# A change to a kernel

A Trainium2 kernel in Tile for eight cores. Each change is traced through the code before it is run; then its result is given, and at the end why.

## The inputs

From the reference program:

~~~python
D_MODEL = 1024
BATCH = 1
SEQ = 1024
DEPTH = 1
CHUNK = 64
LEFT_CHUNKS = 8
BAND = (LEFT_CHUNKS + 1) * CHUNK
HEAD_DIM = 64
A_HEADS = 8
A_WIDTH = A_HEADS * HEAD_DIM
REL_CLIP = 256
B_HEADS = 4
B_QK_WIDTH = B_HEADS * 2 * HEAD_DIM
B_V_WIDTH = B_HEADS * 2 * HEAD_DIM
ROPE_THETA = 500000.0
ROT_DIM = HEAD_DIM // 4
D_FF = 2816
Q_BLOCK = 128
EPS = 1e-6
NEG = -1e30
IN_SIZES = (A_WIDTH, A_WIDTH, A_WIDTH, B_QK_WIDTH, B_QK_WIDTH, B_V_WIDTH, D_MODEL, D_MODEL)
IN_WIDTH = sum(IN_SIZES)
IN_SPLITS = np.cumsum(IN_SIZES)[:-1].tolist()
kernel_name = 'hybrid_chunk_diff_macaron'
_first_inputs = setup_float32
_narrow_inputs = setup_float32
~~~

The reference program's inputs, by name, type and shape, before any split over the cores:

~~~text
x: bfloat16 [1, 1024, 1024]
g_ffn1: bfloat16 [1, 1024]
w_ffn1_gu: bfloat16 [1, 1024, 5632]
w_ffn1_down: bfloat16 [1, 2816, 1024]
g_mix: bfloat16 [1, 1024]
w_in: bfloat16 [1, 1024, 5120]
qn_a: bfloat16 [1, 64]
kn_a: bfloat16 [1, 64]
rel_bias: bfloat16 [1, 513, 8]
qn_b: bfloat16 [1, 64]
kn_b: bfloat16 [1, 64]
lambda_q1: bfloat16 [1, 64]
lambda_k1: bfloat16 [1, 64]
lambda_q2: bfloat16 [1, 64]
lambda_k2: bfloat16 [1, 64]
g_subln: bfloat16 [1, 128]
w_up_a: bfloat16 [1, 512, 1024]
w_up_b: bfloat16 [1, 512, 1024]
w_out: bfloat16 [1, 1024, 1024]
g_ffn2: bfloat16 [1, 1024]
w_ffn2_gu: bfloat16 [1, 1024, 5632]
w_ffn2_down: bfloat16 [1, 2816, 1024]
g_final: bfloat16 [1, 1024]
~~~

## The kernel

This version passes the check below.

~~~python
import math
from contextlib import ExitStack
import numpy as np
import concourse.bass as bass
from concourse import mybir
DT = mybir.dt
AF = mybir.ActivationFunctionType
ALU = mybir.AluOpType
AX = mybir.AxisListType
F32, F32R, BF16 = DT.float32, DT.float32r, DT.bfloat16
GROUPS = [list(range(8))]
ALL = ("core_a", "core_b", "hbm")
EPS = 1e-6
NEG = -1e30
D = 1024
FF = 352
MT = [(0, 128), (128, 128), (256, 96)]
def input_shard_spec():
    return {
        "w_ffn1_down": (None, ALL, None),
        "w_ffn2_down": (None, ALL, None),
        "rel_bias": (None, None, ALL),
    }
def _constants():
    ident = np.eye(128, dtype=np.float32)
    block = np.kron(np.eye(2, dtype=np.float32), np.ones((64, 64), np.float32))
    comb = np.tile(np.eye(64, dtype=np.float32), (2, 2))
    ones = np.ones((128, 128), np.float32)
    rot = np.zeros((128, 128), np.float32)
    for i in range(8):
        rot[64 + 8 + i, 64 + i] = -1.0
        rot[64 + i, 64 + 8 + i] = 1.0
    mats = np.concatenate([ident, block, comb, ones, rot], axis=1)
    pos = np.arange(1024, dtype=np.float32)
    inv = (np.float32(500000.0) ** (-np.arange(0, 16, 2, dtype=np.float32) / np.float32(16))).astype(np.float32)
    ang = pos[:, None] * inv[None, :]
    cos = np.ones((128, 1024), np.float32)
    sin = np.zeros((128, 1024), np.float32)
    for i in range(16):
        cos[64 + i] = np.cos(ang[:, i % 8])
        sin[64 + i] = np.sin(ang[:, i % 8])
    return mats, np.concatenate([cos, sin], axis=1)
def kernel(tc, ins, outs):
    nc = tc.nc
    with ExitStack() as es:
        _body(tc, nc, ins, outs[0], es)
def _body(tc, nc, ins, out, es):
    V, S, G, T, SP = nc.vector, nc.scalar, nc.gpsimd, nc.tensor, nc.sync
    pid = nc.partition_id()
    mats_np, cs_np = _constants()
    mats_d = nc.inline_tensor(mats_np, name="k_mats")
    cs_d = nc.inline_tensor(cs_np, name="k_cs")
    sb = es.enter_context(tc.sbuf_pool(name="sb", bufs=1))
    ps = es.enter_context(tc.psum_pool(name="ps", bufs=1))
    dr = es.enter_context(tc.tile_pool(name="dr", bufs=1, space=bass.MemoryType.DRAM))
    x_d = ins["x"][0]
    def ps_pair(name):
        return ps.tile([128, 1024], F32, name=name, tag="sc", bufs=2)
    def ps_acc(name):
        return ps.tile([128, 512], F32, name=name, tag="acc", bufs=2)
    def ps_tp(shape, dtype, name):
        return ps.tile(shape, dtype, name=name, tag="tp", bufs=2)
    mats = sb.tile([128, 5 * 128], F32, name="mats")
    SP.dma_start(out=mats[:], in_=mats_d[:, :])
    ident = mats[:, 0:128]
    comb = mats[:, 256:384]
    ones = mats[:, 384:512]
    identb = sb.tile([128, 128], BF16, name="identb")
    V.tensor_copy(identb[:], ident)
    xts = {}
    def load_x(t):
        xt = sb.tile([128, 1024], BF16, name="xt", tag="xt", bufs=4)
        SP.dma_start(out=xt[:], in_=x_d[t * 128 : (t + 1) * 128, :])
        xts[t] = xt
    def col(src, n, name):
        b = sb.tile([128, n], BF16, name=name + "_b")
        SP.dma_start(out=b[:], in_=src.rearrange("(k p) -> p k", p=128))
        f = sb.tile([128, n], F32, name=name)
        V.tensor_copy(f[:], b[:])
        return f
    g1 = col(ins["g_ffn1"][0], 8, "g1")
    for t in range(4):
        load_x(t)
    wgu1 = sb.tile([128, 8, 2 * FF], F32R, name="wgu1", tag="slot1")
    def gu_cols(w, k, half):
        return w[0][k * 128 : (k + 1) * 128, bass.ds(pid * FF + half * 8 * FF, FF)]
    for k in range(8):
        st = sb.tile([128, 2, FF], BF16, name="stg", tag="stg", bufs=3)
        for half in range(2):
            SP.dma_start(out=st[:, half, :], in_=gu_cols(ins["w_ffn1_gu"], k, half))
        V.tensor_scalar(
            wgu1[:, k, :], st[:].rearrange("p a b -> p (a b)"), g1[:, k : k + 1], None, ALU.mult
        )
    for t in range(4, 8):
        load_x(t)
    wdn1 = sb.tile([128, 3, 1024], F32R, name="wdn1", tag="slot2")
    for m, (o, n) in enumerate(MT):
        st = sb.tile([128, 1024], BF16, name="stgd", tag="stg", bufs=3)
        SP.dma_start(out=st[:n, :], in_=ins["w_ffn1_down"][0][o : o + n, :])
        G.tensor_copy(wdn1[:n, m, :], st[:n, :])
    xo = sb.tile([128, 2, 512], BF16, name="xo")
    xv = x_d.rearrange("(c t r q) (h d) -> c t r q h d", c=2, t=4, r=8, h=2)
    for c in range(2):
        for h in range(2):
            for t in range(4):
                p0 = h * 64 + t * 16
                SP.dma_start(
                    out=xo[p0 : p0 + 16, c, :],
                    in_=x_d[bass.ds(pid * 16 + (c * 512 + t * 128), 16), h * 512 : (h + 1) * 512],
                )
    w_in = ins["w_in"][0]
    wq = sb.tile([128, 8, 256], F32R, name="wq", tag="slot3")
    wv = sb.tile([128, 8, 192], BF16, name="wv")
    pv = pid // 2
    segs = [
        (0, pid * 64, 64),
        (64, pid * 64 + 1536, 64),
        (128, pid * 64 + 512, 64),
        (192, pid * 64 + 2048, 64),
        (256, pid * 64 + 1024, 64),
        (320, pv * 128 + 2560, 128),
    ]
    for k2 in range(4):
        st = sb.tile([128, 2, 448], BF16, name="stgq", tag="stg", bufs=3)
        for d0, start, n in segs:
            SP.dma_start(
                out=st[:, :, d0 : d0 + n],
                in_=w_in[k2 * 256 : (k2 + 1) * 256, bass.ds(start, n)].rearrange("(k p) n -> p k n", p=128),
            )
        G.tensor_copy(wq[:, 2 * k2 : 2 * k2 + 2, :], st[:, :, 0:256])
        V.tensor_copy(wv[:, 2 * k2 : 2 * k2 + 2, :], st[:, :, 256:448])
    cs = sb.tile([128, 2, 1024], F32, name="cs", tag="slot4")
    SP.dma_start(out=cs[:].rearrange("p a b -> p (a b)"), in_=cs_d[:, :])
    blockr = sb.tile([128, 128], F32R, name="blockr")
    V.tensor_copy(blockr[:], mats[:, 128:256])
    rotr = sb.tile([128, 128], F32R, name="rotr")
    V.tensor_copy(rotr[:], mats[:, 512:640])
    def gain2(a, b, name, mul):
        t = sb.tile([128, 1], BF16, name=name + "_b")
        SP.dma_start(out=t[0:64, :], in_=a.rearrange("(p o) -> p o", o=1))
        SP.dma_start(out=t[64:128, :], in_=b.rearrange("(p o) -> p o", o=1))
        f = sb.tile([128, 1], F32, name=name)
        V.tensor_scalar(f[:], t[:], float(mul), None, ALU.mult)
        return f
    gq = gain2(ins["qn_a"][0], ins["qn_b"][0], "gq", 1.0)
    gk = gain2(ins["kn_a"][0], ins["kn_b"][0], "gk", 8.0)
    gmix = col(ins["g_mix"][0], 8, "gmix")
    gffn2 = col(ins["g_ffn2"][0], 8, "gffn2")
    gsub_b = sb.tile([128, 1], BF16, name="gsub_b")
    SP.dma_start(out=gsub_b[:], in_=ins["g_subln"][0].rearrange("(p o) -> p o", o=1))
    gsub = sb.tile([128, 1], F32, name="gsub")
    V.tensor_scalar(gsub[:], gsub_b[:], 0.8 * math.sqrt(128.0), None, ALU.mult)
    gfin = sb.tile([128, 512], BF16, name="gfin")
    for h in range(2):
        SP.dma_start(
            out=gfin[h * 64 : (h + 1) * 64, :],
            in_=ins["g_final"][:, h * 512 : (h + 1) * 512].to_broadcast([64, 512]),
        )
    V.tensor_scalar(gfin[:], gfin[:], 32.0, None, ALU.mult)
    lam4 = sb.tile([64, 4, 64], BF16, name="lam4")
    for i, n in enumerate(("lambda_q1", "lambda_k1", "lambda_q2", "lambda_k2")):
        SP.dma_start(out=lam4[:, i, :], in_=ins[n][:, :].to_broadcast([64, 64]))
    lpr = sb.tile([64, 2, 64], F32, name="lpr")
    V.tensor_tensor(lpr[:], lam4[:, 0::2, :], lam4[:, 1::2, :], ALU.mult)
    lsum = sb.tile([64, 2], F32, name="lsum")
    V.tensor_reduce(lsum[:], lpr[:], AX.X, ALU.add)
    lexp = sb.tile([64, 2], F32, name="lexp")
    S.activation(lexp[:], lsum[:], AF.Exp)
    neglam = sb.tile([64, 1], F32, name="neglam")
    V.tensor_tensor(neglam[:], lexp[:, 1:2], lexp[:, 0:1], ALU.subtract)
    V.tensor_scalar(neglam[:], neglam[:], 0.2, None, ALU.subtract)
    erev = dr.tile([1, 768], BF16, name="erev")
    rb = sb.tile([1, 513], BF16, name="rb", tag="ost", bufs=3)
    SP.dma_start(out=rb[:], in_=ins["rel_bias"][0].rearrange("a b -> b a"))
    er = sb.tile([1, 768], BF16, name="er", tag="biasb")
    V.tensor_copy(er[:, 0:384], rb[:, 129:513])
    V.tensor_copy(er[:, 384:768], rb[:, 512:513].to_broadcast([1, 384]))
    SP.dma_start(out=erev[:, :], in_=er[:])
    biasb = sb.tile([128, 640], BF16, name="biasb", tag="biasb")
    e0 = erev[:, 0:768]
    SP.dma_start(out=biasb[:], in_=bass.AP(e0.tensor, e0.offset, [[1, 128], [1, 640]]))
    bias = sb.tile([128, 640], F32, name="bias")
    bv = biasb[:, :]
    V.tensor_copy(bias[:], bass.AP(bv.tensor, bv.offset + 639, [list(bv.ap[0]), [-1, 640]]))
    V.memset(bias[0:64, 576:640], NEG)
    V.memset(bias[64:128, 0:64], NEG)
    half = sb.tile([128, 4], F32, name="half")
    V.memset(half[:], -0.5)
    eps64 = sb.tile([128, 1], F32, name="eps64")
    V.memset(eps64[:], 64 * EPS)
    def rstd(out_ap, ss_ap, n):
        V.tensor_scalar(out_ap, ss_ap, n * EPS, None, ALU.add)
        G.tensor_tensor(out_ap, out_ap, half[: out_ap.shape[0], : out_ap.shape[1]], ALU.pow)
    def ffn1_prep(c):
        xT = sb.tile([128, 8, 512], F32R, name="xT", tag="big16", bufs=2)
        rbc = sb.tile([128, 512], F32, name="rbc", tag="rt", bufs=2)
        pr = ps_acc("pr")
        for t in range(4):
            xt = xts[4 * c + t]
            pt = ps_tp([128, 8, 128], BF16, "pt")
            for k in range(8):
                T.transpose(pt[:, k, :], xt[:, k * 128 : (k + 1) * 128], identb[:])
            dst = xT[:, :, t * 128 : (t + 1) * 128]
            if t % 2 == 0:
                V.tensor_copy(dst, pt[:])
            else:
                S.activation(dst, pt[:], AF.Copy)
        for t in range(4):
            xt = xts[4 * c + t]
            junk = sb.tile([128, 1024], BF16, name="junk", tag="junk")
            ss = sb.tile([128, 1], F32, name="ss", tag="ss", bufs=2)
            S.activation(junk[:], xt[:], AF.Square, accum_out=ss[:])
            rstd(ss[:], ss[:], D)
            dg = sb.tile([128, 128], F32, name="dg", tag="dg", bufs=2)
            V.tensor_scalar(dg[:], ident, ss[:], 32.0, ALU.mult, ALU.mult)
            T.matmul(pr[:, t * 128 : (t + 1) * 128], lhsT=ones, rhs=dg[:], start=True, stop=True)
        V.tensor_copy(rbc[:], pr[:])
        return xT, rbc
    def gate_up(wgu, rhs, outv, dtype, rbc):
        mids = []
        for m, (o, n) in enumerate(MT):
            pp = ps_pair("pgu")
            for k in range(8):
                for half in range(2):
                    T.matmul(
                        outv(pp[:n, half * 512 : (half + 1) * 512]),
                        lhsT=wgu[:, k, half * FF + o : half * FF + o + n],
                        rhs=rhs(k),
                        start=(k == 0),
                        stop=(k == 7),
                    )
            th = sb.tile([128, 512], F32, name="th", tag="th", bufs=2)
            if rbc is not None:
                gp = sb.tile([128, 512], F32, name="gp", tag="gp", bufs=2)
                V.tensor_tensor(gp[:n], pp[:n, 0:512], rbc[:n], ALU.mult)
                gs = gp[:n]
            else:
                gs = pp[:n, 0:512]
            us = pp[:n, 512:1024]
            S.activation(th[:n], gs, AF.Tanh, scale=0.5)
            V.scalar_tensor_tensor(th[:n], th[:n], 1.0, gs, ALU.add, ALU.mult)
            if rbc is not None:
                G.tensor_tensor(th[:n], th[:n], rbc[:n], ALU.mult)
            mid = sb.tile([128, 512], dtype, name="mid", tag="mid", bufs=5)
            V.tensor_tensor(mid[:n], th[:n], us, ALU.mult)
            mids.append(mid)
        return mids
    def down_rs(wdn, mid, dtype, own):
        for h in range(2):
            part = sb.tile([128, 4, 512], dtype, name="part", tag="part", bufs=2)
            for t in range(4):
                pd = ps_acc("pd")
                for m, (o, n) in enumerate(MT):
                    T.matmul(
                        pd[:],
                        lhsT=mid[m][:n, t * 128 : (t + 1) * 128],
                        rhs=wdn[:n, m, h * 512 : (h + 1) * 512],
                        start=(m == 0),
                        stop=(m == 2),
                    )
                if t % 2 == 0:
                    S.activation(part[:, t, :], pd[:], AF.Copy)
                else:
                    V.tensor_copy(part[:, t, :], pd[:])
            dst = own[h * 64 : (h + 1) * 64, :]
            with tc.collective(
                replica_groups=GROUPS, shared_outs=[dst], shared_ins=[part[:]], sems=1
            ) as cc:
                (s,) = cc.sems
                inc = cc.remote_dma_broadcast_einops(
                    dst, part[:], remote_sem=s, reduce="R (S q) t d -> S (t q) d", op=ALU.add
                )
                cc.wait_inc(s, inc, acquire=[dst], acquire_for_writing=[part[:]])
    def all_gather(dst, src):
        with tc.collective(replica_groups=GROUPS, shared_outs=[dst], sems=1) as cc:
            (s,) = cc.sems
            inc = cc.remote_dma_broadcast_einops(dst, src, remote_sem=s, repeat="R p f -> S p R f")
            cc.wait_inc(s, inc, acquire=[dst])
    def own_rstd(xa):
        junk = sb.tile([128, 512], BF16, name="junk2", tag="junk")
        ss = sb.tile([128, 1], F32, name="ss2", tag="ss", bufs=2)
        S.activation(junk[:], xa, AF.Square, accum_out=ss[:])
        pc = ps_tp([128, 1], F32, "pc")
        T.matmul(pc[:], lhsT=comb, rhs=ss[:], start=True, stop=True)
        r = sb.tile([128, 1], F32, name="rr", tag="rr", bufs=2)
        rstd(r[:], pc[:], D)
        return r
    def norm_T(xa, gain, outs_):
        r = own_rstd(xa)
        hn = sb.tile([128, 512], F32, name="hn", tag="hn")
        V.tensor_scalar(hn[:], xa, r[:], 32.0, ALU.mult, ALU.mult)
        pt = ps_tp([128, 4, 128], F32, "pth")
        for j in range(4):
            T.transpose(pt[:, j, :], hn[:, j * 128 : (j + 1) * 128], ident)
        for o in outs_:
            for h in range(2):
                V.tensor_tensor(
                    o[:, h * 4 : (h + 1) * 4, :],
                    pt[:, :, h * 64 : (h + 1) * 64],
                    gain[:, h * 4 : (h + 1) * 4].unsqueeze(2).to_broadcast([128, 4, 64]),
                    ALU.mult,
                )
    x1 = [sb.tile([128, 512], F32, name=f"x1_{c}") for c in range(2)]
    own, x2 = x1, x1
    h2b = sb.tile([128, 8, 128], BF16, name="h2b")
    hall = [None, None]
    flat = lambda a: a
    def ffn1_gu(c, prep):
        xT, rbc = prep
        return gate_up(wgu1, lambda k: xT[:, k, :], flat, F32R, rbc)
    def own1(c):
        V.scalar_tensor_tensor(x1[c][:], own[c][:], 0.25, xo[:, c, :], ALU.mult, ALU.add)
        h2 = sb.tile([128, 8, 64], F32R, name="h2", tag="h2")
        norm_T(x1[c][:], gmix, [h2, h2b[:, :, c * 64 : (c + 1) * 64]])
        hall[c] = sb.tile([128, 8, 512], F32R, name="hall", tag="big16", bufs=2)
        all_gather(hall[c][:], h2[:].rearrange("p k j -> p (k j)"))
    T1 = [sb.tile([128, 512], F32R, name=f"T1_{c}", tag="rt", bufs=2) for c in range(2)]
    T2 = sb.tile([128, 1024], F32R, name="T2")
    vt = sb.tile([128, 8, 192], BF16, name="vt")
    def hview(hl, k):
        return hl[:, :, k * 64 : (k + 1) * 64].rearrange("p r (t q) -> p t r q", t=4)
    def hout(a):
        return a.rearrange("p (t r q) -> p t r q", t=4, r=8)
    def qkv(c):
        hl = hall[c]
        cosv = cs[:, 0, c * 512 : (c + 1) * 512]
        sinv = cs[:, 1, c * 512 : (c + 1) * 512]
        for i, (gain, dst) in enumerate(((gq, T1[c][:]), (gk, T2[:, c * 512 : (c + 1) * 512]))):
            pq = ps_acc("pq")
            for k in range(8):
                T.matmul(
                    hout(pq[:]), lhsT=wq[:, k, i * 128 : (i + 1) * 128], rhs=hview(hl, k), start=(k == 0), stop=(k == 7)
                )
            sq = sb.tile([128, 512], F32R, name="sq", tag="th", bufs=2)
            S.activation(sq[:], pq[:], AF.Square)
            pss = ps_tp([128, 512], F32, "pss")
            T.matmul(pss[:], lhsT=blockr[:], rhs=sq[:], start=True, stop=True)
            rs = sb.tile([128, 512], F32, name="rs", tag="gp", bufs=2)
            S.activation(rs[:], pss[:], AF.Ln, bias=eps64[:])
            S.activation(rs[:], rs[:], AF.Exp, scale=-0.5)
            qn = sb.tile([128, 512], F32R, name="qn", tag="qn")
            V.scalar_tensor_tensor(qn[:], pq[:], gain[:], rs[:], ALU.mult, ALU.mult)
            prt = ps_tp([128, 512], F32, "prt")
            T.matmul(prt[:], lhsT=rotr[:], rhs=qn[:], start=True, stop=True)
            qc = sb.tile([128, 512], F32, name="qc", tag="th", bufs=2)
            V.tensor_tensor(qc[:], qn[:], cosv, ALU.mult)
            rsn = sb.tile([128, 512], F32, name="rsn", tag="gp", bufs=2)
            V.tensor_tensor(rsn[:], prt[:], sinv, ALU.mult)
            V.tensor_tensor(dst, qc[:], rsn[:], ALU.add)
        hv = sb.tile([128, 8, 512], BF16, name="hv", tag="part", bufs=2)
        for k in range(8):
            G.tensor_copy(hout(hv[:, k, :]), hview(hl, k))
        for t in range(4):
            pvv = ps_tp([128, 192], F32, "pvv")
            for k in range(8):
                T.matmul(
                    pvv[:],
                    lhsT=hv[:, k, t * 128 : (t + 1) * 128],
                    rhs=wv[:, k, :],
                    start=(k == 0),
                    stop=(k == 7),
                )
            S.activation(vt[:, c * 4 + t, :], pvv[:], AF.Copy)
    rc = [None, None]
    def attention(c):
        ost = sb.tile([128, 4, 192], BF16, name="ost", tag="ost", bufs=3)
        for bl in range(4):
            b = 4 * c + bl
            for typ in range(2):
                k0 = max(0, b - 4) if typ == 0 else 0
                n = b - k0 + 1
                W = n * 128
                rows = slice(0, 64) if typ == 0 else slice(64, 128)
                psc = ps_pair("psc")
                for j in range(0, W, 512):
                    w = min(512, W - j)
                    T.matmul(
                        psc[:, j : j + w],
                        lhsT=T1[c][rows, bl * 128 : (bl + 1) * 128],
                        rhs=T2[rows, k0 * 128 + j : k0 * 128 + j + w],
                        start=True,
                        stop=True,
                    )
                nmx = sb.tile([128, 1], F32, name="nmx", tag="nmx", bufs=4)
                rsum = sb.tile([128, 1], F32, name="rsum", tag="rsum", bufs=4)
                p = sb.tile([128, 1024], BF16, name="p", tag="xt", bufs=4)
                if typ == 0:
                    sA = sb.tile([128, 640], F32, name="sA", tag="sA")
                    V.tensor_tensor(sA[:, :W], psc[:, :W], bias[:, 640 - W :], ALU.add)
                    V.tensor_reduce(nmx[:], sA[:, :W], AX.X, ALU.max, negate=True)
                    src = sA
                else:
                    V.memset(psc[0:64, W - 64 : W], NEG)
                    V.tensor_reduce(nmx[:], psc[:, :W], AX.X, ALU.max, negate=True)
                    src = psc
                S.activation(p[:, :W], src[:, :W], AF.Exp, bias=nmx[:], accum_out=rsum[:])
                ppt = ps_tp([128, 8, 128], BF16, "ppt")
                for j in range(n):
                    T.transpose(ppt[:, j, :], p[:, j * 128 : (j + 1) * 128], identb[:])
                pT = sb.tile([128, 8, 128], BF16, name="pT", tag="xt", bufs=4)
                if typ == 0:
                    V.tensor_copy(pT[:, :n, :], ppt[:, :n, :])
                else:
                    S.activation(pT[:, :n, :], ppt[:, :n, :], AF.Copy)
                dv = slice(0, 64) if typ == 0 else slice(64, 192)
                nv = dv.stop - dv.start
                po = ps_acc("po")
                for j in range(n):
                    T.matmul(
                        po[:, :nv], lhsT=pT[:, j, :], rhs=vt[:, k0 + j, dv], start=(j == 0), stop=(j == n - 1)
                    )
                rin = sb.tile([128, 1], F32, name="rin", tag="rin", bufs=4)
                V.reciprocal(rin[:], rsum[:])
                V.tensor_scalar(ost[:, bl, dv], po[:, :nv], rin[:], None, ALU.mult)
        rc[c] = sb.tile([64, 8, 192], BF16, name="rc", tag="stg", bufs=3)
        with tc.collective(replica_groups=GROUPS, shared_outs=[rc[c][:]], sems=1) as cc:
            (s,) = cc.sems
            inc = cc.remote_dma_broadcast_einops(
                rc[c][:], ost[:], remote_sem=s, rearrange="R (S q) t d -> S (t q) R d"
            )
            cc.wait_inc(s, inc, acquire=[rc[c][:]])
    wup = sb.tile([128, 8, 1024], BF16, name="wup", tag="slot1")
    wout = sb.tile([128, 8, 1024], BF16, name="wout", tag="slot2")
    hall3 = [None, None]
    def load_late():
        SP.dma_start(out=wup[:, 0:4, :], in_=ins["w_up_a"][0].rearrange("(k p) n -> p k n", p=128))
        SP.dma_start(out=wup[:, 4:8, :], in_=ins["w_up_b"][0].rearrange("(k p) n -> p k n", p=128))
        SP.dma_start(out=wout[:], in_=ins["w_out"][0].rearrange("(k p) n -> p k n", p=128))
    tg = sb.tile([128, 16, 128], DT.float16, name="tg")
    wgs = []
    def load_gate(i):
        w = sb.tile([128, 8, 256], BF16, name="wg", tag="wg", bufs=2)
        SP.dma_start(
            out=w[:], in_=w_in[:, 3072 + i * 256 : 3072 + (i + 1) * 256].rearrange("(k p) n -> p k n", p=128)
        )
        wgs.append(w)
    def gates(i):
        w = wgs[i]
        pg = ps_acc("pg")
        for m in range(2):
            for k in range(8):
                T.matmul(
                    pg[:, m * 128 : (m + 1) * 128],
                    lhsT=w[:, k, m * 128 : (m + 1) * 128],
                    rhs=h2b[:, k, :],
                    start=(k == 0),
                    stop=(k == 7),
                )
        S.activation(tg[:, 2 * i : 2 * i + 2, :].rearrange("p a b -> p (a b)"), pg[:, 0:256], AF.Tanh, scale=0.5)
    def mix(c):
        r_ = rc[c]
        ob = sb.tile([64, 4, 128], F32, name="ob", tag="hn")
        V.scalar_tensor_tensor(ob[:], r_[:, 1::2, 64:192], neglam[:], r_[:, 0::2, 64:192], ALU.mult, ALU.add)
        sq = sb.tile([64, 4, 128], F32, name="obsq", tag="th", bufs=2)
        S.activation(sq[:], ob[:], AF.Square)
        ss = sb.tile([64, 4], F32, name="obss", tag="ss", bufs=2)
        V.tensor_reduce(ss[:], sq[:], AX.X, ALU.add)
        rstd(ss[:], ss[:], 128)
        obn = sb.tile([64, 4, 128], BF16, name="obn", tag="junk")
        V.tensor_tensor(obn[:], ob[:], ss[:].unsqueeze(2).to_broadcast([64, 4, 128]), ALU.mult)
        oac = sb.tile([64, 8, 64], BF16, name="oac", tag="oac")
        G.tensor_copy(oac[:], r_[:, :, 0:64])
        pt = ps_tp([128, 8, 64], BF16, "pto")
        for j in range(4):
            T.transpose(
                pt[:, j, :],
                oac[:].rearrange("p a b -> p (a b)")[:, j * 128 : (j + 1) * 128],
                identb[0:64, 0:64],
            )
            T.transpose(pt[:, 4 + j, :], obn[:, j, :], identb[0:64, 0:64])
        oT = sb.tile([128, 8, 64], BF16, name="oT", tag="oT")
        V.tensor_copy(oT[:, 0:4, :], pt[:, 0:4, :])
        V.tensor_scalar(oT[:, 4:8, :], pt[:, 4:8, :], gsub[:], None, ALU.mult)
        pu = ps_pair("pu")
        for ab in range(2):
            for m in range(8):
                o = ab * 512 + m * 64
                for k in range(4):
                    T.matmul(
                        pu[:, o : o + 64],
                        lhsT=wup[:, ab * 4 + k, m * 128 : (m + 1) * 128],
                        rhs=oT[:, ab * 4 + k, :],
                        start=(k == 0),
                        stop=(k == 3),
                    )
        yy = [sb.tile([128, 512], F32, name="yy", tag="gp", bufs=2) for _ in range(2)]
        for ab in range(2):
            V.scalar_tensor_tensor(
                yy[ab][:].rearrange("p (m j) -> p m j", j=64),
                tg[:, ab * 8 : (ab + 1) * 8, c * 64 : (c + 1) * 64],
                1.0,
                pu[:, ab * 512 : (ab + 1) * 512].rearrange("p (m j) -> p m j", j=64),
                ALU.add,
                ALU.mult,
            )
        y = sb.tile([128, 8, 64], BF16, name="y", tag="y")
        V.tensor_tensor(y[:].rearrange("p a b -> p (a b)"), yy[0][:], yy[1][:], ALU.add)
        px = ps_acc("px")
        for k in range(8):
            for h in range(2):
                T.matmul(
                    px[h * 64 : (h + 1) * 64, :],
                    lhsT=y[:, k, :],
                    rhs=wout[:, k, h * 512 : (h + 1) * 512],
                    start=(k == 0),
                    stop=(k == 7),
                )
        V.scalar_tensor_tensor(x2[c][:], px[:], 0.5, x1[c][:], ALU.mult, ALU.add)
        h3 = sb.tile([128, 8, 64], BF16, name="h3", tag="ost", bufs=3)
        norm_T(x2[c][:], gffn2, [h3])
        hall3[c] = sb.tile([128, 8, 512], BF16, name="hall3", tag="big16", bufs=2)
        all_gather(hall3[c][:], h3[:].rearrange("p k j -> p (k j)"))
    wgu2 = sb.tile([128, 8, 2 * FF], BF16, name="wgu2", tag="slot3")
    wdn2 = sb.tile([128, 3, 1024], BF16, name="wdn2", tag="slot4")
    def load_ffn2():
        for half in range(2):
            SP.dma_start(
                out=wgu2[:, :, half * FF : (half + 1) * FF],
                in_=ins["w_ffn2_gu"][0][:, bass.ds(pid * FF + half * 8 * FF, FF)].rearrange("(k p) n -> p k n", p=128),
            )
        for m, (o, n) in enumerate(MT):
            SP.dma_start(out=wdn2[:n, m, :], in_=ins["w_ffn2_down"][0][o : o + n, :])
    def ffn2(c):
        hl = hall3[c]
        mid = gate_up(wgu2, lambda k: hview(hl, k), hout, BF16, None)
        down_rs(wdn2, mid, BF16, ownb[c])
    ownb = [sb.tile([128, 512], BF16, name=f"ownb{c}") for c in range(2)]
    def final(c):
        x3 = sb.tile([128, 512], F32, name="x3", tag="hn")
        V.scalar_tensor_tensor(x3[:], ownb[c][:], 0.25, x2[c][:], ALU.mult, ALU.add)
        r = own_rstd(x3[:])
        o = sb.tile([128, 512], BF16, name="o", tag="ost", bufs=3)
        V.scalar_tensor_tensor(o[:], x3[:], r[:], gfin[:], ALU.mult, ALU.mult)
        fin = sb.tile([128, 8, 512], BF16, name="fin", tag="big16", bufs=2)
        all_gather(fin[:], o[:])
        ov = out[0]
        for h in range(2):
            for t in range(4):
                p0 = h * 64 + t * 16
                r0 = c * 512 + t * 128
                SP.dma_start(
                    out=ov[r0 : r0 + 128, h * 512 : (h + 1) * 512].rearrange("(r q) d -> q r d", q=16),
                    in_=fin[p0 : p0 + 16, :, :],
                )
    prep0 = ffn1_prep(0)
    mid0 = ffn1_gu(0, prep0)
    prep1 = ffn1_prep(1)
    down_rs(wdn1, mid0, F32, own[0])
    mid1 = ffn1_gu(1, prep1)
    for i in range(2):
        load_gate(i)
    own1(0)
    down_rs(wdn1, mid1, F32, own[1])
    load_late()
    qkv(0)
    own1(1)
    attention(0)
    qkv(1)
    load_ffn2()
    attention(1)
    for i in range(8):
        gates(i)
        if i + 2 < 8:
            load_gate(i + 2)
    mix(0)
    mix(1)
    ffn2(0)
    final(0)
    ffn2(1)
    final(1)
~~~

## The check

Each version is built for the chip and then run in the instruction-level simulator with its race detector on. The run must end, and the outputs must be finite and agree with the reference within bounds. A version can fail by a data race, a semaphore race, a deadlock, NaN or inf, wrong values, a read of memory that it has not written, or a refusal by the build. The simulator fills memory that was never written with NaN and refuses most reads of bytes that still belong to an earlier tile. Tile gives a tile its slot at its first write; tiles of one tag take their slots in the order in which the code first writes them, while other ready work may be reordered; a deadlock over slots is found when the kernel is built.

## Change 1, to the kernel above

~~~diff
--- before.py
+++ after.py
@@ -1,5 +1,6 @@
 import math
 from contextlib import ExitStack
+import ml_dtypes
 import numpy as np
 import concourse.bass as bass
 from concourse import mybir
@@ -34,12 +35,9 @@
     pos = np.arange(1024, dtype=np.float32)
     inv = (np.float32(500000.0) ** (-np.arange(0, 16, 2, dtype=np.float32) / np.float32(16))).astype(np.float32)
     ang = pos[:, None] * inv[None, :]
-    cos = np.ones((128, 1024), np.float32)
-    sin = np.zeros((128, 1024), np.float32)
-    for i in range(16):
-        cos[64 + i] = np.cos(ang[:, i % 8])
-        sin[64 + i] = np.sin(ang[:, i % 8])
-    return mats, np.concatenate([cos, sin], axis=1)
+    cos = np.tile(np.cos(ang).T, (2, 1))
+    sin = np.tile(np.sin(ang).T, (2, 1))
+    return mats, np.concatenate([cos, sin], axis=1).astype(np.float32)
 def kernel(tc, ins, outs):
     nc = tc.nc
     with ExitStack() as es:
@@ -48,6 +46,7 @@
     V, S, G, T, SP = nc.vector, nc.scalar, nc.gpsimd, nc.tensor, nc.sync
     pid = nc.partition_id()
     mats_np, cs_np = _constants()
+    ident_d = nc.inline_tensor(np.eye(128).astype(ml_dtypes.bfloat16), name="k_ident")
     mats_d = nc.inline_tensor(mats_np, name="k_mats")
     cs_d = nc.inline_tensor(cs_np, name="k_cs")
     sb = es.enter_context(tc.sbuf_pool(name="sb", bufs=1))
@@ -60,36 +59,47 @@
         return ps.tile([128, 512], F32, name=name, tag="acc", bufs=2)
     def ps_tp(shape, dtype, name):
         return ps.tile(shape, dtype, name=name, tag="tp", bufs=2)
+    identb = sb.tile([128, 128], BF16, name="identb")
+    SP.dma_start(out=identb[:], in_=ident_d[:, :])
+    xts = {}
+    def load_x(t):
+        xt = sb.tile([128, 1024], BF16, name="xt", tag="xt", bufs=4)
+        SP.dma_start(out=xt[:], in_=x_d[t * 128 : (t + 1) * 128, :])
+        xts[t] = xt
+    def col(src, n, name, eng):
+        b = sb.tile([128, n], BF16, name=name + "_b")
+        eng.dma_start(out=b[:], in_=src.rearrange("(k p) -> p k", p=128))
+        f = sb.tile([128, n], F32, name=name)
+        V.tensor_copy(f[:], b[:])
+        return f
+    load_x(0)
+    g1 = col(ins["g_ffn1"][0], 8, "g1", S)
+    wgu1 = sb.tile([128, 8, 2 * FF], F32R, name="wgu1", tag="slot1")
+    gu_v = ins["w_ffn1_gu"][0].rearrange("k (h f) -> k h f", h=2)
+    stw = [sb.tile([128, 4, 2, FF], BF16, name="stw", tag="part", bufs=2) for _ in range(2)]
+    def load_gu(k):
+        S.dma_start(
+            out=stw[k // 4][:, k % 4, :, :], in_=gu_v[k * 128 : (k + 1) * 128, :, bass.ds(pid * FF, FF)]
+        )
+    for t in range(1, 4):
+        load_gu(2 * (t - 1))
+        load_gu(2 * (t - 1) + 1)
+        load_x(t)
+    load_gu(6)
+    load_gu(7)
     mats = sb.tile([128, 5 * 128], F32, name="mats")
     SP.dma_start(out=mats[:], in_=mats_d[:, :])
     ident = mats[:, 0:128]
     comb = mats[:, 256:384]
     ones = mats[:, 384:512]
-    identb = sb.tile([128, 128], BF16, name="identb")
-    V.tensor_copy(identb[:], ident)
-    xts = {}
-    def load_x(t):
-        xt = sb.tile([128, 1024], BF16, name="xt", tag="xt", bufs=4)
-        SP.dma_start(out=xt[:], in_=x_d[t * 128 : (t + 1) * 128, :])
-        xts[t] = xt
-    def col(src, n, name):
-        b = sb.tile([128, n], BF16, name=name + "_b")
-        SP.dma_start(out=b[:], in_=src.rearrange("(k p) -> p k", p=128))
-        f = sb.tile([128, n], F32, name=name)
-        V.tensor_copy(f[:], b[:])
-        return f
-    g1 = col(ins["g_ffn1"][0], 8, "g1")
-    for t in range(4):
-        load_x(t)
-    wgu1 = sb.tile([128, 8, 2 * FF], F32R, name="wgu1", tag="slot1")
-    def gu_cols(w, k, half):
-        return w[0][k * 128 : (k + 1) * 128, bass.ds(pid * FF + half * 8 * FF, FF)]
     for k in range(8):
-        st = sb.tile([128, 2, FF], BF16, name="stg", tag="stg", bufs=3)
-        for half in range(2):
-            SP.dma_start(out=st[:, half, :], in_=gu_cols(ins["w_ffn1_gu"], k, half))
-        V.tensor_scalar(
-            wgu1[:, k, :], st[:].rearrange("p a b -> p (a b)"), g1[:, k : k + 1], None, ALU.mult
+        eng = G if k in (3, 6) else V
+        eng.tensor_scalar(
+            wgu1[:, k, :],
+            stw[k // 4][:, k % 4, :, :].rearrange("p a b -> p (a b)"),
+            g1[:, k : k + 1],
+            None,
+            ALU.mult,
         )
     for t in range(4, 8):
         load_x(t)
@@ -98,16 +108,6 @@
         st = sb.tile([128, 1024], BF16, name="stgd", tag="stg", bufs=3)
         SP.dma_start(out=st[:n, :], in_=ins["w_ffn1_down"][0][o : o + n, :])
         G.tensor_copy(wdn1[:n, m, :], st[:n, :])
-    xo = sb.tile([128, 2, 512], BF16, name="xo")
-    xv = x_d.rearrange("(c t r q) (h d) -> c t r q h d", c=2, t=4, r=8, h=2)
-    for c in range(2):
-        for h in range(2):
-            for t in range(4):
-                p0 = h * 64 + t * 16
-                SP.dma_start(
-                    out=xo[p0 : p0 + 16, c, :],
-                    in_=x_d[bass.ds(pid * 16 + (c * 512 + t * 128), 16), h * 512 : (h + 1) * 512],
-                )
     w_in = ins["w_in"][0]
     wq = sb.tile([128, 8, 256], F32R, name="wq", tag="slot3")
     wv = sb.tile([128, 8, 192], BF16, name="wv")
@@ -120,21 +120,34 @@
         (256, pid * 64 + 1024, 64),
         (320, pv * 128 + 2560, 128),
     ]
-    for k2 in range(4):
-        st = sb.tile([128, 2, 448], BF16, name="stgq", tag="stg", bufs=3)
+    for k4 in range(2):
+        st = sb.tile([128, 4, 448], BF16, name="stgq", tag="wg", bufs=2)
         for d0, start, n in segs:
             SP.dma_start(
                 out=st[:, :, d0 : d0 + n],
-                in_=w_in[k2 * 256 : (k2 + 1) * 256, bass.ds(start, n)].rearrange("(k p) n -> p k n", p=128),
+                in_=w_in[k4 * 512 : (k4 + 1) * 512, bass.ds(start, n)].rearrange("(k p) n -> p k n", p=128),
             )
-        G.tensor_copy(wq[:, 2 * k2 : 2 * k2 + 2, :], st[:, :, 0:256])
-        V.tensor_copy(wv[:, 2 * k2 : 2 * k2 + 2, :], st[:, :, 256:448])
+        G.tensor_copy(wq[:, 4 * k4 : 4 * k4 + 4, :], st[:, :, 0:256])
+        G.tensor_copy(wv[:, 4 * k4 : 4 * k4 + 4, :], st[:, :, 256:448])
     cs = sb.tile([128, 2, 1024], F32, name="cs", tag="slot4")
-    SP.dma_start(out=cs[:].rearrange("p a b -> p (a b)"), in_=cs_d[:, :])
+    G.memset(cs[:, 0, :], 1.0)
+    G.memset(cs[:, 1, :], 0.0)
+    SP.dma_start(out=cs[64:80, :, :].rearrange("p a b -> p (a b)"), in_=cs_d[:, :])
     blockr = sb.tile([128, 128], F32R, name="blockr")
-    V.tensor_copy(blockr[:], mats[:, 128:256])
+    G.tensor_copy(blockr[:], mats[:, 128:256])
     rotr = sb.tile([128, 128], F32R, name="rotr")
-    V.tensor_copy(rotr[:], mats[:, 512:640])
+    G.tensor_copy(rotr[:], mats[:, 512:640])
+    identr = sb.tile([128, 128], F32R, name="identr")
+    G.tensor_copy(identr[:], mats[:, 0:128])
+    xo = sb.tile([128, 2, 512], BF16, name="xo")
+    for c in range(2):
+        for h in range(2):
+            for t in range(4):
+                p0 = h * 64 + t * 16
+                SP.dma_start(
+                    out=xo[p0 : p0 + 16, c, :],
+                    in_=x_d[bass.ds(pid * 16 + (c * 512 + t * 128), 16), h * 512 : (h + 1) * 512],
+                )
     def gain2(a, b, name, mul):
         t = sb.tile([128, 1], BF16, name=name + "_b")
         SP.dma_start(out=t[0:64, :], in_=a.rearrange("(p o) -> p o", o=1))
@@ -144,8 +157,8 @@
         return f
     gq = gain2(ins["qn_a"][0], ins["qn_b"][0], "gq", 1.0)
     gk = gain2(ins["kn_a"][0], ins["kn_b"][0], "gk", 8.0)
-    gmix = col(ins["g_mix"][0], 8, "gmix")
-    gffn2 = col(ins["g_ffn2"][0], 8, "gffn2")
+    gmix = col(ins["g_mix"][0], 8, "gmix", SP)
+    gffn2 = col(ins["g_ffn2"][0], 8, "gffn2", SP)
     gsub_b = sb.tile([128, 1], BF16, name="gsub_b")
     SP.dma_start(out=gsub_b[:], in_=ins["g_subln"][0].rearrange("(p o) -> p o", o=1))
     gsub = sb.tile([128, 1], F32, name="gsub")
@@ -216,19 +229,27 @@
             T.matmul(pr[:, t * 128 : (t + 1) * 128], lhsT=ones, rhs=dg[:], start=True, stop=True)
         V.tensor_copy(rbc[:], pr[:])
         return xT, rbc
-    def gate_up(wgu, rhs, outv, dtype, rbc):
-        mids = []
+    def gate_up(wgu, rhs, outv, dtype, rbc, lead=1):
+        mids, pps = [], {}
+        def mms(ms):
+            for m in ms:
+                pps[m] = ps_pair("pgu")
+            for k in range(8):
+                for m in ms:
+                    o, n = MT[m]
+                    for half in range(2):
+                        T.matmul(
+                            outv(pps[m][:n, half * 512 : (half + 1) * 512]),
+                            lhsT=wgu[:, k, half * FF + o : half * FF + o + n],
+                            rhs=rhs(k),
+                            start=(k == 0),
+                            stop=(k == 7),
+                        )
+        mms(range(lead))
         for m, (o, n) in enumerate(MT):
-            pp = ps_pair("pgu")
-            for k in range(8):
-                for half in range(2):
-                    T.matmul(
-                        outv(pp[:n, half * 512 : (half + 1) * 512]),
-                        lhsT=wgu[:, k, half * FF + o : half * FF + o + n],
-                        rhs=rhs(k),
-                        start=(k == 0),
-                        stop=(k == 7),
-                    )
+            if m >= lead:
+                mms([m])
+            pp = pps[m]
             th = sb.tile([128, 512], F32, name="th", tag="th", bufs=2)
             if rbc is not None:
                 gp = sb.tile([128, 512], F32, name="gp", tag="gp", bufs=2)
@@ -245,7 +266,8 @@
             V.tensor_tensor(mid[:n], th[:n], us, ALU.mult)
             mids.append(mid)
         return mids
-    def down_rs(wdn, mid, dtype, own):
+    def down_send(wdn, mid, dtype, rv):
+        parts = []
         for h in range(2):
             part = sb.tile([128, 4, 512], dtype, name="part", tag="part", bufs=2)
             for t in range(4):
@@ -262,15 +284,19 @@
                     S.activation(part[:, t, :], pd[:], AF.Copy)
                 else:
                     V.tensor_copy(part[:, t, :], pd[:])
-            dst = own[h * 64 : (h + 1) * 64, :]
-            with tc.collective(
-                replica_groups=GROUPS, shared_outs=[dst], shared_ins=[part[:]], sems=1
-            ) as cc:
-                (s,) = cc.sems
+            parts.append(part)
+        with tc.collective(replica_groups=GROUPS, shared_outs=[rv[:]], sems=2) as cc:
+            for h in range(2):
+                dst = rv[h * 64 : (h + 1) * 64, :, :]
                 inc = cc.remote_dma_broadcast_einops(
-                    dst, part[:], remote_sem=s, reduce="R (S q) t d -> S (t q) d", op=ALU.add
-                )
-                cc.wait_inc(s, inc, acquire=[dst], acquire_for_writing=[part[:]])
+                    dst, parts[h][:], remote_sem=cc.sems[h], rearrange="R (S q) t d -> S (t q) R d"
+                )
+                cc.wait_inc(cc.sems[h], inc, acquire=[dst])
+    def part_sum(rv, idt):
+        pa = ps_acc("psum")
+        for r in range(8):
+            T.matmul(pa[:], lhsT=idt, rhs=rv[:, r, :], start=(r == 0), stop=(r == 7))
+        return pa
     def all_gather(dst, src):
         with tc.collective(replica_groups=GROUPS, shared_outs=[dst], sems=1) as cc:
             (s,) = cc.sems
@@ -301,15 +327,21 @@
                     ALU.mult,
                 )
     x1 = [sb.tile([128, 512], F32, name=f"x1_{c}") for c in range(2)]
-    own, x2 = x1, x1
+    x2 = x1
+    rv1, rv2 = [None, None], [None, None]
     h2b = sb.tile([128, 8, 128], BF16, name="h2b")
     hall = [None, None]
     flat = lambda a: a
     def ffn1_gu(c, prep):
         xT, rbc = prep
-        return gate_up(wgu1, lambda k: xT[:, k, :], flat, F32R, rbc)
+        mid = gate_up(wgu1, lambda k: xT[:, k, :], flat, F32R, rbc, lead=2 - c)
+        return mid
+    def ffn1_down(c, mid):
+        rv1[c] = sb.tile([128, 8, 512], F32R, name="rv1", tag="big16", bufs=2)
+        down_send(wdn1, mid, F32R, rv1[c])
     def own1(c):
-        V.scalar_tensor_tensor(x1[c][:], own[c][:], 0.25, xo[:, c, :], ALU.mult, ALU.add)
+        pa = part_sum(rv1[c], identr[:])
+        V.scalar_tensor_tensor(x1[c][:], pa[:], 0.25, xo[:, c, :], ALU.mult, ALU.add)
         h2 = sb.tile([128, 8, 64], F32R, name="h2", tag="h2")
         norm_T(x1[c][:], gmix, [h2, h2b[:, :, c * 64 : (c + 1) * 64]])
         hall[c] = sb.tile([128, 8, 512], F32R, name="hall", tag="big16", bufs=2)
@@ -385,15 +417,16 @@
                 rsum = sb.tile([128, 1], F32, name="rsum", tag="rsum", bufs=4)
                 p = sb.tile([128, 1024], BF16, name="p", tag="xt", bufs=4)
                 if typ == 0:
-                    sA = sb.tile([128, 640], F32, name="sA", tag="sA")
-                    V.tensor_tensor(sA[:, :W], psc[:, :W], bias[:, 640 - W :], ALU.add)
-                    V.tensor_reduce(nmx[:], sA[:, :W], AX.X, ALU.max, negate=True)
-                    src = sA
+                    sA = sb.tile([128, 640], F32, name="sA", tag="sA", bufs=2)
+                    V.tensor_tensor_reduce(
+                        sA[:, :W], psc[:, :W], bias[:, 640 - W :], -1.0, 3e38, ALU.add, ALU.min, nmx[:]
+                    )
+                    src, sgn = sA, -1.0
                 else:
                     V.memset(psc[0:64, W - 64 : W], NEG)
                     V.tensor_reduce(nmx[:], psc[:, :W], AX.X, ALU.max, negate=True)
-                    src = psc
-                S.activation(p[:, :W], src[:, :W], AF.Exp, bias=nmx[:], accum_out=rsum[:])
+                    src, sgn = psc, 1.0
+                S.activation(p[:, :W], src[:, :W], AF.Exp, bias=nmx[:], scale=sgn, accum_out=rsum[:])
                 ppt = ps_tp([128, 8, 128], BF16, "ppt")
                 for j in range(n):
                     T.transpose(ppt[:, j, :], p[:, j * 128 : (j + 1) * 128], identb[:])
@@ -523,11 +556,12 @@
     def ffn2(c):
         hl = hall3[c]
         mid = gate_up(wgu2, lambda k: hview(hl, k), hout, BF16, None)
-        down_rs(wdn2, mid, BF16, ownb[c])
-    ownb = [sb.tile([128, 512], BF16, name=f"ownb{c}") for c in range(2)]
+        rv2[c] = sb.tile([128, 8, 512], BF16, name="rv2", tag=("slot1", "slot2")[c])
+        down_send(wdn2, mid, BF16, rv2[c])
     def final(c):
         x3 = sb.tile([128, 512], F32, name="x3", tag="hn")
-        V.scalar_tensor_tensor(x3[:], ownb[c][:], 0.25, x2[c][:], ALU.mult, ALU.add)
+        pa = part_sum(rv2[c], identb[:])
+        V.scalar_tensor_tensor(x3[:], pa[:], 0.25, x2[c][:], ALU.mult, ALU.add)
         r = own_rstd(x3[:])
         o = sb.tile([128, 512], BF16, name="o", tag="ost", bufs=3)
         V.scalar_tensor_tensor(o[:], x3[:], r[:], gfin[:], ALU.mult, ALU.mult)
@@ -545,16 +579,16 @@
     prep0 = ffn1_prep(0)
     mid0 = ffn1_gu(0, prep0)
     prep1 = ffn1_prep(1)
-    down_rs(wdn1, mid0, F32, own[0])
+    ffn1_down(0, mid0)
     mid1 = ffn1_gu(1, prep1)
-    for i in range(2):
-        load_gate(i)
     own1(0)
-    down_rs(wdn1, mid1, F32, own[1])
-    load_late()
+    ffn1_down(1, mid1)
+    load_gate(0)
+    load_gate(1)
     qkv(0)
     own1(1)
     attention(0)
+    load_late()
     qkv(1)
     load_ffn2()
     attention(1)
~~~

### Trace

1. The hunks in order.
 - `ml_dtypes` is imported. `_constants` now returns a cos/sin table of 16 rows.
 - `ident_d` is added, and `identb` comes by DMA. `col` gets an `eng` argument, and `load_gu` on the scalar queue fills two `stw` tiles in tag "part". `mats` loads later, and the `wgu1` scaling is split between V and G.
 - The `xo` loads move later, and `xv` goes.
 - `stgq` becomes two tiles of tag "wg". `cs` gets two memsets plus a DMA into rows 64 to 79. `identr` is new, and some copies move to G.
 - `gate_up` gains `lead`. `down_rs` becomes `down_send` (copies, not adds) plus `part_sum` on the tensor engine.
 - `rv1` joins "big16". `rv2` joins "slot1" and "slot2". `ownb` goes.
 - `sA` gets two buffers and `tensor_tensor_reduce`. `load_gate` and `load_late` move.

2. Rope table. `ang` is [1024, 8], so `np.cos(ang).T` is [8, 1024] and `np.tile(..., (2, 1))` gives 16 rows, row i holding frequency i % 8, as the removed loop did. `cs_d` is [16, 2048] and `cs[64:80, :, :]` flattens to [16, 2048]. Other rows hold 1.0 and 0.0 from `G.memset`. The DMA overwrites bytes of the same tile, and Tile orders that write after the memsets. The values match.

3. First loads. `gu_v` views 5632 columns as [k, 2, 2816], and `bass.ds(pid * FF, FF)` for pid 7 ends at 2464 + 352 = 2816. The removed offset `pid * FF + half * 8 * FF` is the same column. Trips: t=1 loads 0 and 1, t=2 loads 2 and 3, t=3 loads 4 and 5, then 6 and 7. All eight k are written before the scaling reads `stw[k // 4][:, k % 4]`. `pid` is now used on the scalar queue. `nc.partition_id()` names no engine, and its builder is not printed. Issuing DMA from ACT is a hardware DGE path and casts nothing here.

4. Are names used before they exist? `identb` is written by its DMA before any transpose. `ident`, `ones` and `comb` are bound before the functions that close over them run. `gu_cols` and `xv` have no remaining user. `half` inside `mms` is local, so `rstd` still sees the -0.5 tile.

5. GpSimd operands. `eng.tensor_scalar` for k = 3 and 6 reads `stw` and `g1` and writes `wgu1`, all SBUF. The copies to `wv`, `blockr`, `rotr` and `identr` read and write SBUF. No PSUM operand reaches G.

6. `gate_up` with `lead=2 - c`. For c=0, two pairs of tag "sc" (2 slots, 4 banks) are taken, and each half is its own bank, so four groups interleave in k without sharing a bank or clearing each other's bits. The third pair is first written only after the code for m=0 has read `pps[0]`; its slot can come free. For c=1 and ffn2, lead is 1, and the old order returns. PSUM stays at 4 + 2 + 2 banks.

7. "part": `stw` is 4 x 2 x 352 x 2 = 5632 bytes, `part` F32R 8192, `hv` 8192, two slots. Order: stw0, stw1, part h0, part h1, the second pair of parts, `hv`, `hv`, the ffn2 parts. `down_send` holds both parts until the collective, exactly two slots, and asks for no third meanwhile. The next pair waits for the sends, which depend on nothing later.

8. "big16" is where a slot cycle would show. First writes: xT0, xT1, rv1[0], hall[0], rv1[1], hall[1], hall3[0], hall3[1], fin, fin. rv1[0] needs xT0, last read in `mid0`. hall[0] needs xT1, read by `mid1`, which precedes `own1(0)`. rv1[1] takes rv1[0]'s slot after `part_sum`. hall[1] needs hall[0], last read in `qkv(0)`, called before `own1(1)`. hall3[0] needs rv1[1], read in `own1(1)`. Every wait points backwards in the code.

9. The other tags. rv2[0] wants "slot1" after `wup`, rv2[1] "slot2" after `wout`; both are last read in `mix(1)`, before `ffn2(0)`. `load_late` after `attention(0)` still precedes `mix(0)` and needs only `wgu1` and `wdn1`, finished by `ffn1_down(1)`. "wg" runs stgq, stgq, gate 0, gate 1 and the later gates; the stgq tiles are freed by copies already written, each gate by the matmuls of `gates(i)`, written before `load_gate(i + 2)`.

10. The collective. Source `part` is [(S q)=128, 4, 512]; the target is [(t q)=64, 8, 512], which is `rv[h * 64 : (h + 1) * 64]`. Each h has its own semaphore, `cc.sems[h]`, so one half's increments cannot meet the other's wait. `acquire=[dst]` covers 64 partitions, and the two together cover all `part_sum` reads. Dropping `shared_ins` goes with dropping the reduce; remote cores no longer receive accumulates. The source read before slot reuse rests on Tile's tracking of the send.

11. `part_sum`. Eight matmuls with identity add rv[:, r, :] into one 512-column bank, start at r=0. That equals the old add over R. `identr` with F32R `rv1`, and `identb` with BF16 `rv2`, match dtypes. `pa` is the only PSUM tensor in each following vector instruction. In `own1`, `x1` is written from `pa` and `xo`, so it no longer doubles as a target.

12. Attention. The call gives sA = (psc + bias) x -1 with a minimum from 3e38, so nmx = -max. The activation with scale -1 yields exp(psc + bias - max). Masked places are +1e30, negated to -1e30, and vanish. If scale acted otherwise the values would break, but -1.0 with `ALU.min` and `sgn` agree with each other. One PSUM and one SBUF input are legal.

13. Space, in bytes per partition. slot1 to slot4: 22528 + 16384 + 11264 + 8192 = 58368. big16 32768, part 16384, mid 10240, xt 8192, stg 9216, wg 8192: 84992, giving 143360. th 4096, gp 4096, rt 4096, x1 4096, T2 4096, tg 4096: 167936. ost 4608, sA 5120, mats 2560, bias 2560, biasb 1536: 184320. wv, vt 6144; xo, junk, hn, h2, h2b, qn 12288: 202752. oac, oT, y, gfin, dg 5120; blockr, rotr, identr 1536; lam4, lpr 1024; identb 256: 210688. About 33 small tiles at 32 bytes add 1056: 211744. The limit is about 208 KiB, about 212,800, so about 1,100 remain. Net growth is 2560 + 512 - 2048 = 1024.

14. Weighing. No certain fault was met. What remains is the thin space margin, the scalar-queue use of `pid`, and the argument meaning of `tensor_tensor_reduce`. The riskiest new access is the tensor engine's read of `rv`, filled by other cores, closed by `cc.wait_inc(cc.sems[h], inc, acquire=[dst])` for each half. The forecast is that the version passes.

Verdict before the run: it passes the check (chance of passing: 80 in 100).

### Result

The version passed the check.

## Why change 1 passed

A near version deadlocked:

~~~text
concourse.bass_interp.DeadlockException: Deadlock detected!
Tile rv2_1845 (needed by I-1888, InstRemoteDMABroadcastHostgenTriggerAnt from kernel.py::288) is waiting for a slot of tag 'part' of pool 'sb' (bufs=2); all of that tag's slots are held by part_1846, part_1867.
If the tiles on a line above must be live at the same time, raise bufs= for their tag or give some of them another tag.
Core 0, ins I-1890, InstRemoteDMABroadcastHostgenTriggerAnt from kernel.py::291 deadlocked waiting for instruction I-1888, InstRemoteDMABroadcastHostgenTriggerAnt from kernel.py::288 to complete in instruction I-1890
[cut]
~~~

From that version to this one:

~~~diff
--- before.py
+++ after.py
@@ -557,5 +557,5 @@
         hl = hall3[c]
         mid = gate_up(wgu2, lambda k: hview(hl, k), hout, BF16, None)
-        rv2[c] = sb.tile([128, 8, 512], BF16, name="rv2", tag="part", bufs=2)
+        rv2[c] = sb.tile([128, 8, 512], BF16, name="rv2", tag=("slot1", "slot2")[c])
         down_send(wdn2, mid, BF16, rv2[c])
     def final(c):
~~~

The place that could most easily have broken is the slot of the receive buffer in `ffn2`. `down_send` first fills two `part` tiles of a tag with two slots and sends only after both exist: `parts.append(part)` runs for both `h`, then the collective copies `parts[h][:]` into `rv`. The receive tile gets its slot at its first write, which for Tile is the opening of that collective, ahead of the send, so it must have a slot while both parts are still held.

In the near version `rv2[c]` also carried `tag="part"`. The message shows the outcome: `rv2_1845`, needed by I-1888, from the line that opens the collective, waits for a slot of tag 'part', and all slots are held by `part_1846` and `part_1867`. The parts are released only after the sends that read them, and the send cannot start without `rv2`. Three tiles must be live in two slots.

The line `tag=("slot1", "slot2")[c]` breaks the cycle. Those tags last held `wup` and `wout`, whose last readers are in `mix(1)`, called before `ffn2(0)`. For ffn1, `rv1` is in "big16", where each earlier holder's last reader is likewise written before the next tile's first write. That a slot is given at the first write is in the check's text; that the parts keep theirs until the sends have read them is what the message shows.

The trace in hindsight. The forecast was right. Steps 7 to 9 decided it: two parts held until the collective with "asks for no third meanwhile", and `rv2` in "slot1" and "slot2" after `wup` and `wout`. Step 13 recounts as written, down to the roughly 1,100 bytes that remain. One clause of step 10 is false: "remote cores no longer receive accumulates". With `reduce=` each receiver pulled its slice from the `part` tiles of all eight cores, which is why `part` stood in `shared_ins`; the `rearrange=` form is a push by each sender. The verdict does not rest on that clause. The pass settles the space margin, `pid` on the scalar queue and the meaning of `tensor_tensor_reduce` in the simulator; step 14 left the last two as guesses. Nothing here is settled for a chip.

To carry over. When a send is changed to run after several source tiles of one tag are all filled, count the tiles of that tag live at that send against its `bufs`; a receive tile of the same tag counts too, because it needs its slot when the collective opens, ahead of the send.
